# A change to a kernel

A Trainium2 kernel in Tile. Each change is traced through the code before it is run; then its result is given, and at the end why.

## The inputs

From the reference program:

~~~python
D_MODEL = 1024
BATCH = 1
SEQ = 256
DEPTH = 2
N_MIXERS = 2
N_CONV_LAYERS = (DEPTH + 1) // 2
N_MLA_LAYERS = DEPTH // 2
N_DENSE_LAYERS = (DEPTH + 1) // 2
N_MOE_LAYERS = DEPTH // 2
CONV_WIDTH = 3
N_HEADS = 8
QK_NOPE_DIM = 128
QK_ROPE_DIM = 64
QK_HEAD_DIM = QK_NOPE_DIM + QK_ROPE_DIM
V_HEAD_DIM = 128
Q_LORA_RANK = 384
KV_LORA_RANK = 256
ROPE_THETA = 10000.0
Q_BLOCK = 128
D_FF_DENSE = 2816
N_EXPERTS = 8
TOP_K = 2
D_FF_EXPERT = 2048
EPS = 1e-6
DEPTH_2 = 1
HEAD_DIM = 64
A_Q_HEADS = 8
A_KV_HEADS = 2
A_GROUP = A_Q_HEADS // A_KV_HEADS
B_HEADS = 4
B_V_DIM = 2 * HEAD_DIM
A_Q = A_Q_HEADS * HEAD_DIM
A_KV = A_KV_HEADS * HEAD_DIM
B_QK = B_HEADS * 2 * HEAD_DIM
B_V = B_HEADS * B_V_DIM
MIX_WIDTH = A_Q + B_V
IN_WIDTH = A_Q + 2 * A_KV + 2 * B_QK + B_V
D_FF = 4 * D_MODEL
GRID_W = 64
REL_BUCKETS = 32
REL_MAX_DIST = 128
_drawn_inputs = setup_inputs
def setup_inputs(seed=0):
    out = dict(first_inputs(seed))
    for name, value in second_inputs(seed + 1).items():
        if name != "x":
            out[name + "_2"] = value
    return out
def setup_inputs(seed=0):
    import zlib
    import numpy as np
    out = dict(_drawn_inputs(seed))
    spreads = {}
    factors = {'mla_q_a_norm': 8.0,
     'mla_kv_a_norm': 5.695,
     'mla_q_norm': 8.0,
     'mla_k_norm': 7.214,
     'a_q_norm_g_2': 8.0,
     'a_k_norm_g_2': 8.0,
     'b_k_norm_g_2': 10.461,
     'lambda_q1_2': 8.717,
     'lambda_k2_2': 24.414,
     'b_q_norm_g_2': 2.696,
     'b_subln_g_2': 5.709,
     'mlp_norm_g_2': 2.717}
    for name, (base, spread) in spreads.items():
        noise = np.random.default_rng([zlib.crc32(name.encode()), seed]).standard_normal(out[name].shape)
        drawn = base * np.exp(spread * noise) if base else spread * noise
        out[name] = __import__('jax').numpy.asarray(drawn.astype(out[name].dtype))
    for name, factor in factors.items():
        out[name] = (out[name] * factor).astype(out[name].dtype)
    return out
~~~

## The kernel

This version passes the check below. Parts that the changes do not touch are left out, as marked.

~~~python
import math
from contextlib import ExitStack
import numpy as np
import concourse.bass as bass
import concourse.tile as tile
from concourse import mybir
from concourse._compat import with_exitstack
F32 = mybir.dt.float32
F32R = mybir.dt.float32r
BF16 = mybir.dt.bfloat16
I32 = mybir.dt.int32
AF = mybir.ActivationFunctionType
OP = mybir.AluOpType
AX = mybir.AxisListType
P = 128
T = 256
D = 1024
KD = D // P
EPS = 1e-6
NEG = float(np.finfo(np.float32).min)
H, NOPE, ROPE, QK, DV = 8, 128, 64, 192, 128
QL, KL = 384, 256
FF = 2816
E, FE = 8, 2048
FF2 = 4096
LAMBDA_INIT = 0.8 - 0.6 * math.exp(-0.3 * 0)
RAW_BUFS = 8
UNIT_BUFS = 4
AHEAD = 2
IN_ORDER = (512, 0, 768, 1280, 256, 1024, 1536, 1792, 2048)
OUT_ORDER = (0, 512, 256, 768)
@with_exitstack
def block_kernel(ctx: ExitStack, tc: tile.TileContext, i, out):
    nc = tc.nc
    const = ctx.enter_context(tc.tile_pool(name="const", bufs=1))
    small = ctx.enter_context(tc.tile_pool(name="small", bufs=2))
    raws = ctx.enter_context(tc.tile_pool(name="raws", bufs=RAW_BUFS))
    units = ctx.enter_context(tc.tile_pool(name="units", bufs=UNIT_BUFS))
    acts = ctx.enter_context(tc.tile_pool(name="acts", bufs=2))
    hts = ctx.enter_context(tc.tile_pool(name="hts", bufs=2))
    psum = ctx.enter_context(tc.tile_pool(name="psum", bufs=8, space=bass.MemoryType.PSUM))
    dram = ctx.enter_context(tc.tile_pool(name="dram", bufs=1, space=bass.MemoryType.DRAM))
    def bank(name="bank"):
        return psum.tile([P, 512], F32, tag="b", name=name)
    def mm(o, lhsT, rhs, start, stop):
        nc.tensor.matmul(o, lhsT, rhs, start=start, stop=stop)
    def blocks(n, width=P):
        return [slice(k * width, (k + 1) * width) for k in range(n)]
    x = const.tile([P, 2, D], F32, name="x")
    for t in range(2):
        nc.sync.dma_start(x[:, t], i["x"][0, t * P : (t + 1) * P, :])
    def load(src, a, b):
        t = raws.tile([P, 2048], F32, tag="raw", name="raw")
        v = t[:, : a * b].rearrange("p (a b) -> p a b", a=a)
        nc.sync.dma_start(v, src.rearrange("(a p) b -> p a b", p=P))
        return v
    def split(v):
        a, b = v.shape[1], v.shape[2]
        hi = units.tile([P, 1024], F32R, tag="hi", name="w_hi")
        lo = units.tile([P, 1024], F32R, tag="lo", name="w_lo")
        hv = hi[:, : a * b].rearrange("p (a b) -> p a b", a=a)
        lv = lo[:, : a * b].rearrange("p (a b) -> p a b", a=a)
        nc.scalar.copy(hv, v)
        nc.vector.tensor_tensor(lv, v, hv.bitcast(F32), op=OP.subtract)
        return hv, lv
    def rows_of(w, order=None):
        for c in order or range(0, w.shape[0], 256):
            v = load(w[c : c + 256, :], 2, D)
            for k in range(2):
                yield split(v[:, k : k + 1])
    def columns_of(w):
        for c in range(0, w.shape[1], 256):
            v = load(w[:, c : c + 256], KD, 256)
            for fs in blocks(2):
                yield split(v[:, :, fs])
    def widths(n):
        return [min(512, n - c) // P for c in range(0, n, 512)]
# ... lines 78 to 90 left out
    def weight_parts():
        w = i["conv_w_in"][0]
        upper = [columns_of(w[:, g * D : (g + 1) * D]) for g in (1, 2, 0)]
        for _ in range(0, KD, 2):
# ... lines 95 to 104 left out
        for p, (qs, ks) in enumerate(zip(blocks(4, 384), blocks(4, 512))):
# ... lines 106 to 113 left out
        for e in range(E):
            for cs in blocks(FE // 512, 512):
# ... lines 116 to 120 left out
                if lower is not None:
                    for _ in range(4):
                        yield next(lower)
                if cs.start == 0:
                    lower = rows_of(i["moe_w_down"][0][e])
        yield from lower
# ... lines 127 to 134 left out
    ready = []
    def get():
        while len(ready) <= AHEAD:
            ready.append(next(stream, None))
        return ready.pop(0)
    def hilo(hi, lo, src, scale=None):
        if scale is None:
            nc.scalar.copy(hi, src)
            nc.vector.tensor_tensor(lo, src, hi.bitcast(F32), op=OP.subtract)
        else:
            nc.scalar.activation(hi, src, AF.Copy, scale=scale)
            nc.vector.scalar_tensor_tensor(lo, src, scale, hi.bitcast(F32), op0=OP.mult, op1=OP.subtract)
    def mm3(o, a_hi, a_lo, w_hi, w_lo, start, stop):
        mm(o, a_hi, w_hi, start, False)
        mm(o, a_lo, w_hi, False, False)
        mm(o, a_hi, w_lo, False, stop)
    def proj_T(h):
        o = bank().rearrange("p (f t) -> p f t", f=2)
        for f in range(2):
            hi, lo = get()
            for k in range(KD):
                mm(o[:, f], hi[:, k], h[0][:, k], k == 0, False)
                mm(o[:, f], hi[:, k], h[1][:, k], False, False)
            for k in range(KD):
                mm(o[:, f], lo[:, k], h[0][:, k], False, k == KD - 1)
        return o
    def new_acc():
        return [[bank("acc") for _ in range(2)] for _ in range(2)]
    def down(acc, parts, first=False, last=False):
        def one(t, n, a, k, w, start, stop):
            ts, ns = slice(t * P, (t + 1) * P), slice(n * 512, (n + 1) * 512)
            mm3(acc[t][n], a[0][:, k, ts], a[1][:, k, ts], w[0][:, 0, ns], w[1][:, 0, ns], start, stop)
        plain = parts[:-2] if last else parts
        for a, k in plain:
            w = get()
            for t in range(2):
                for n in range(2):
                    one(t, n, a, k, w, first, False)
            first = False
        if last:
            ws = [get() for _ in range(2)]
            for t in range(2):
                for n in range(2):
                    for (a, k), w in zip(parts[-2:], ws):
                        one(t, n, a, k, w, False, w is ws[1])
    ident = const.tile([P, P], F32, name="ident")
    nc.gpsimd.memset(ident, 1.0)
    nc.gpsimd.affine_select(ident, ident, pattern=[[-1, P]], base=0, channel_multiplier=1,
                            compare_op=OP.is_equal, fill=0.0)
    mhalf = const.tile([P, 32], F32, name="mhalf")
    nc.vector.memset(mhalf, -0.5)
    def row_bcast(pool, src, n, name, **kw):
        t = pool.tile([P, n], F32, name=name, **kw)
        nc.scalar.dma_start(t, bass.AP(tensor=src.tensor, offset=src.offset, ap=[[0, P], [1, n]]))
        return t
    gain_rows = iter([i["norm_mix"][0], i["norm_ffn"][0], i["norm_mix"][1], i["norm_ffn"][1],
                      i["attn_norm_g_2"][0], i["mlp_norm_g_2"][0]])
    def next_gain():
        src = next(gain_rows, None)
        return None if src is None else row_bcast(acts, src, D, "gain", bufs=1)
    gain = [next_gain()]
    cols = const.tile([P, 64], F32, name="cols")
    col_of = {}
    def columns(pool):
        rows = pool.tile([P, P], F32, name="rows")
        nc.vector.memset(rows, 0.0)
        r = 0
        for name, src, n in (
            ("cw0", i["conv_w"][0, 0], 8), ("cw1", i["conv_w"][0, 1], 8), ("cw2", i["conv_w"][0, 2], 8),
            ("qa", i["mla_q_a_norm"][0], 3), ("kva", i["mla_kv_a_norm"][0], 2),
            ("gq", i["mla_q_norm"][0][0:NOPE], 1), ("gk", i["mla_k_norm"][0][0:NOPE], 1),
            ("sub", i["b_subln_g_2"][0], 1), ("bq", i["b_q_norm_g_2"][0], 1), ("bk", i["b_k_norm_g_2"][0], 1),
        ):
            if name in ("bq", "bk"):
                for s in blocks(2, 64):
                    nc.scalar.dma_start(rows[r : r + 1, s], src.rearrange("(r p) -> r p", r=1))
            else:
                nc.scalar.dma_start(rows[r : r + n, :], src.rearrange("(r p) -> r p", p=P))
            col_of[name] = (r, n)
            r += n
        b = bank()
        nc.tensor.transpose(b[:, :P], rows, ident)
        nc.vector.tensor_copy(cols, b[:, :64])
        nc.vector.tensor_tensor(col("gk"), col("gk"), col("gq"), op=OP.mult)
        nc.vector.tensor_tensor(col("bk"), col("bk"), col("bq"), op=OP.mult)
        nc.vector.tensor_scalar(col("sub"), col("sub"), 1.0 - LAMBDA_INIT, None, op0=OP.mult)
    def col(name):
        r0, n = col_of[name]
        return cols[:, r0 : r0 + n]
    def power(ms, m):
        rs = small.tile([P, 32], F32, name="rs")
        nc.gpsimd.tensor_tensor(rs[:, :m], ms, mhalf[:, :m], op=OP.pow)
        return rs[:, :m]
    def norm(acc=None):
        hi = hts.tile([P, KD, T], F32R, tag="hT_hi", name="hT_hi")
        lo = hts.tile([P, KD, T], F32R, tag="hT_lo", name="hT_lo")
        xn = acts.tile([P, 2, D], F32, tag="xn", name="xn", bufs=1)
        g = gain[0]
        rs = []
        for t in range(2):
            ss = small.tile([P, 2], F32, name="ss")
            for n, ns in enumerate(blocks(2, 512)):
                if acc is not None:
                    nc.vector.tensor_tensor(x[:, t, ns], x[:, t, ns], acc[t][n], op=OP.add)
                nc.scalar.activation(xn[:, t, ns], x[:, t, ns], AF.Square, accum_out=ss[:, n : n + 1])
            ms = small.tile([P, 1], F32, name="ms")
            nc.vector.tensor_scalar(ms, ss[:, 0:1], ss[:, 1:2], 1.0 / D, op0=OP.add, op1=OP.mult)
            nc.vector.tensor_scalar(ms, ms, EPS, None, op0=OP.add)
            rs.append(power(ms, 1))
        for t, ts in enumerate(blocks(2)):
            for n, ns in enumerate(blocks(2, 512)):
                nc.vector.scalar_tensor_tensor(xn[:, t, ns], x[:, t, ns], rs[t], g[:, ns], op0=OP.mult, op1=OP.mult)
                b = bank()
                v = b.rearrange("p (k t) -> p k t", k=4)
                for k, ks in enumerate(blocks(8)[4 * n : 4 * n + 4]):
                    nc.tensor.transpose(v[:, k], xn[:, t, ks], ident)
                hilo(hi[:, 4 * n : 4 * n + 4, ts], lo[:, 4 * n : 4 * n + 4, ts], v)
        gain[0] = next_gain()
        return (hi, lo), xn
    def transposed(src, n, g):
        hi = hts.tile([P, n, T], F32R, tag="hT_hi", name="hT_hi")
        lo = hts.tile([P, n, T], F32R, tag="hT_lo", name="hT_lo")
        for k0 in range(0, n, 2):
            v = bank().rearrange("p (k t) -> p k t", k=2)
            m = min(2, n - k0)
            for k in range(k0, k0 + m):
                for t, ts in enumerate(blocks(2)):
                    nc.tensor.transpose(v[:, k - k0, ts], src[:, t, k * P : (k + 1) * P], ident)
            for k in range(k0, k0 + m):
                hilo(hi[:, k], lo[:, k], v[:, k - k0], g[:, k : k + 1])
        return hi, lo
    mla_tab = const.tile([P, 2, 4, 64], F32, name="mla_tab")
    axial_tab = const.tile([P, 2, 4, 64], F32, name="axial_tab")
    causal = const.tile([P, 384], F32, name="causal")
    lam = const.tile([P, 2], F32, name="lam")
    nlam = const.tile([P, 1], F32, name="nlam")
    wide_d = dram.tile([P, 4, 512], F32, name="wide_d")
    def mla_tables(pool):
        invf = row_bcast(pool, i["c_invf"], 32, "invf")
        posi = pool.tile([P, 2], I32, name="posi")
# ... lines 275 to 277 left out
        posf = pool.tile([P, 2], F32, name="posf")
        nc.vector.tensor_copy(posf, posi)
        angles = pool.tile([P, 2, 2, 32], F32, name="angles")
# ... lines 281 to 283 left out
        turns = pool.tile([P, 2, 32], F32, name="turns")
        whole = pool.tile([P, 2, 32], I32, name="whole")
# ... lines 286 to 293 left out
        over = pool.tile([P, 2, 32], F32, name="over")
# ... lines 295 to 303 left out
        sines = pool.tile([P, 2, 2, 32], F32, name="sines")
        nc.scalar.activation(sines, angles, AF.Sin)
        sin, cos = sines[:, 0], sines[:, 1]
        nsin = pool.tile([P, 2, 32], F32, name="nsin")
# ... lines 308 to 317 left out
    def axial_tables(pool):
        axc = pool.tile([P, 2, 64], F32, name="axc")
        axs = pool.tile([P, 2, 64], F32, name="axs")
# ... lines 321 to 331 left out
    def bias_rows(pool):
        rb = pool.tile([32, 4], F32, name="rb")
        nc.scalar.dma_start(rb, i["rel_bias_2"])
        onehot = pool.tile([32, 512], F32, name="onehot")
        nc.scalar.dma_start(onehot, i["c_bucket"])
        wide = pool.tile([4, 512], F32, name="wide")
        b = bank()
        mm(b[:4], rb, onehot, True, True)
        nc.vector.tensor_copy(wide, b[:4])
        nc.scalar.dma_start(wide_d.rearrange("p h c -> h p c"), wide[:, None, :].to_broadcast([4, P, 512]))
    def lambda_sums(pool):
        lams = [row_bcast(pool, i[f"lambda_{n}_2"][0], 64, f"lam_{n}") for n in ("q1", "k1", "q2", "k2")]
        lj = pool.tile([P, 64], F32, name="lj")
        for s in range(2):
            nc.vector.scalar_tensor_tensor(lj, lams[2 * s], 1.0, lams[2 * s + 1], op0=OP.mult, op1=OP.mult,
                                           accum_out=lam[:, s : s + 1])
    def negated_lambda():
        nc.scalar.activation(lam, lam, AF.Exp)
        nc.vector.tensor_tensor(nlam, lam[:, 1:2], lam[:, 0:1], op=OP.subtract)
        nc.vector.tensor_scalar(nlam, nlam, -LAMBDA_INIT, None, op0=OP.add)
    with tc.tile_pool(name="conv", bufs=2) as cp, tc.tile_pool(name="tables", bufs=1) as tp:
        h, _ = norm()
        y = [hts.tile([P, KD, T], F32R, tag=f"hT_{s}", name=f"y_{s}") for s in ("hi", "lo")]
        for f0 in range(0, KD, 2):
            pc = proj_T(h)
            c_sb = cp.tile([P, 2, T], F32, name="c_sb")
# ... lines 358 to 361 left out
            v = cp.tile([P, 2, T + 2], F32, name="v")
            nc.vector.memset(v[:, :, 0:2], 0.0)
            nc.vector.tensor_tensor(v[:, :, 2:], c_sb, pu, op=OP.mult)
            cv = cp.tile([P, 2, T], F32, name="cv")
            for f in range(2):
                cw = [col(f"cw{k}")[:, f0 + f : f0 + f + 1] for k in range(3)]
                nc.vector.tensor_scalar(cv[:, f], v[:, f, 0:T], cw[0], None, op0=OP.mult)
                for k in (1, 2):
                    nc.vector.scalar_tensor_tensor(cv[:, f], v[:, f, k : k + T], cw[k], cv[:, f],
                                                   op0=OP.mult, op1=OP.add)
            pb = proj_T(h)
            yv = cp.tile([P, 2, T], F32, name="yv")
# ... lines 374 to 376 left out
        acc = new_acc()
        down(acc, [(y, k) for k in range(KD)], True, True)
    def ffn(n_ff, make):
        acc, waiting = None, []
        sizes = widths(n_ff)
        for n, size in enumerate(sizes + [0]):
            made = [make() for _ in range(size // 2)]
            if n:
                acc = acc or new_acc()
                down(acc, waiting, n == 1, n == len(sizes))
            waiting = [(a, k) for a in made for k in range(2)]
        return acc
    def new_parts(pool, shape):
        return [pool.tile(shape, F32R, name=f"a_{s}") for s in ("hi", "lo")]
    h, _ = norm(acc)
    with tc.tile_pool(name="parts0", bufs=4) as parts:
        def gated():
            pg = proj_T(h)
            sg = acts.tile([P, 2, T], F32, tag="sg", name="sg")
            nc.scalar.activation(sg, pg, AF.Silu)
            pu = proj_T(h)
            nc.vector.tensor_tensor(sg, sg, pu, op=OP.mult)
            a = new_parts(parts, [P, 2, T])
            hilo(a[0], a[1], sg)
            return a
        acc = ffn(FF, gated)
    h, _ = norm(acc)
    with tc.tile_pool(name="mla", bufs=1) as mp, tc.tile_pool(name="heads", bufs=2) as hp:
        negated_lambda()
        acc = new_acc()
        cut = ((0, QL), (QL, KL + ROPE))
        for k in range(0, KD, 2):
            ws = [get(), get()]
            for t, ts in enumerate(blocks(2)):
                for n, (c, width) in enumerate(cut):
                    cs = slice(c, c + width)
                    for j, w in enumerate(ws):
                        mm3(acc[t][n][:, :width], h[0][:, k + j, ts], h[1][:, k + j, ts], w[0][:, 0, cs], w[1][:, 0, cs],
                            k + j == 0, k + j == KD - 1)
        room = acts.tile([P, 2, D], F32, tag="xn", name="room", bufs=1)
        cq, ckv, junk = room[:, :, :QL], room[:, :, QL : QL + KL], room[:, :, QL + KL :]
        ss = mp.tile([P, 4], F32, name="ss4")
        ms = mp.tile([P, 4], F32, name="ms4")
        kr = mp.tile([P, 2, ROPE], F32, name="kr")
        ssr = mp.tile([P, 2], F32, name="ssr")
        for t in range(2):
            nc.scalar.activation(cq[:, t], acc[t][0][:, :QL], AF.Square, accum_out=ss[:, 2 * t : 2 * t + 1])
            nc.scalar.activation(ckv[:, t], acc[t][1][:, :KL], AF.Square, accum_out=ss[:, 2 * t + 1 : 2 * t + 2])
            nc.vector.tensor_scalar(ms[:, 2 * t : 2 * t + 1], ss[:, 2 * t : 2 * t + 1], 1.0 / QL, EPS,
                                    op0=OP.mult, op1=OP.add)
            nc.vector.tensor_scalar(ms[:, 2 * t + 1 : 2 * t + 2], ss[:, 2 * t + 1 : 2 * t + 2], 1.0 / KL, EPS,
                                    op0=OP.mult, op1=OP.add)
            rs = power(ms[:, 2 * t : 2 * t + 2], 2)
            nc.vector.tensor_scalar(cq[:, t], acc[t][0][:, :QL], rs[:, 0:1], None, op0=OP.mult)
# ... lines 431 to 434 left out
        for t in range(2):
            nc.scalar.activation(junk[:, t, :ROPE], kr[:, t], AF.Square, accum_out=ssr[:, t : t + 1])
        nc.vector.tensor_scalar(ssr, ssr, 1.0 / QK, EPS, op0=OP.mult, op1=OP.add)
        def rotate(dst, src, tab, n, tmp):
            a, b = (v[:, None, :].to_broadcast([P, n, 64]) for v in tab)
            nc.vector.tensor_tensor(tmp, src, a, op=OP.mult)
            nc.vector.tensor_tensor(dst[:, :, 0:32], src[:, :, 32:64], b[:, :, 0:32], op=OP.mult)
            nc.vector.tensor_tensor(dst[:, :, 32:64], src[:, :, 0:32], b[:, :, 32:64], op=OP.mult)
            nc.gpsimd.tensor_tensor(dst, dst, tmp, op=OP.add)
        kr1 = mp.tile([P, 2, 1, ROPE], F32, name="kr1")
        krt = mp.tile([P, 1, ROPE], F32, name="krt")
        for t in range(2):
            rotate(kr1[:, t], kr[:, t, None, :], (mla_tab[:, t, 2], mla_tab[:, t, 3]), 1, krt)
        oT = [hts.tile([P, H, T], F32R, tag=f"hT_{s}", name=f"o_{s}") for s in ("hi", "lo")]
        def two_heads(p):
            wa, wb, wc = get(), get(), get()
            bq, bkv = [bank() for _ in range(2)], [bank() for _ in range(2)]
            for t, ts in enumerate(blocks(2)):
# ... lines 453 to 459 left out
            ss = hp.tile([P, 8], F32, name="ss8")
            junk = hp.tile([P, QK], F32, name="junk")
            for t in range(2):
                for hh in range(2):
                    c = 2 * t + hh
                    nc.scalar.activation(junk, qv[t][:, hh], AF.Square, accum_out=ss[:, c : c + 1])
                    nc.scalar.activation(junk[:, :NOPE], kv[t][:, hh, :NOPE], AF.Square, accum_out=ss[:, 4 + c : 5 + c])
            yield
            nc.vector.tensor_scalar(ss[:, 0:4], ss[:, 0:4], QK * EPS, None, op0=OP.add)
            for t in range(2):
                cs = slice(4 + 2 * t, 6 + 2 * t)
                nc.vector.tensor_scalar(ss[:, cs], ss[:, cs], 1.0 / QK, ssr[:, t : t + 1], op0=OP.mult, op1=OP.add)
            r = hp.tile([P, 8], F32, name="r8")
            nc.gpsimd.tensor_tensor(r, ss, mhalf[:, :8], op=OP.pow)
            q_sb = hp.tile([P, 2, 384], F32, name="q_sb")
            k_sb = hp.tile([P, 2, 384], F32, name="k_sb")
            v_sb = hp.tile([P, 2, 2, DV], F32, name="v_sb")
            tmp = hp.tile([P, 2, 2, ROPE], F32, name="tmp")
# ... lines 478 to 488 left out
            qT = hp.tile([P, 3, T], F32, name="qT")
            kT = hp.tile([P, 3, T], F32, name="kT")
# ... lines 491 to 503 left out
            for hh in range(2):
# ... lines 505 to 509 left out
                s = hp.tile([P, 384], F32, name="s", bufs=4)
                mx = hp.tile([P, 2], F32, name="mx", bufs=4)
                sm = hp.tile([P, 2], F32, name="sm", bufs=4)
# ... lines 513 to 527 left out
            for s, sm in probs:
# ... lines 529 to 531 left out
                pT = hp.tile([P, 384], F32, name="pT", bufs=4)
# ... lines 533 to 540 left out
        def advance(tasks):
            for task in list(tasks):
                if next(task, tasks) is tasks:
                    tasks.remove(task)
# ... lines 545 to 555 left out
        down(acc, [(oT, k) for k in range(4, 8)], False, True)
    with tc.tile_pool(name="moe", bufs=1) as ep, tc.tile_pool(name="parts1", bufs=3) as parts:
        slots = ep.tile([P, T], F32, name="slots")
        nc.gpsimd.iota(slots, pattern=[[1, T]], base=-4096, channel_multiplier=0, allow_small_or_imprecise_dtypes=True)
        pos = ep.tile([P, 2, E], F32, name="pos")
        gate = ep.tile([P, 2, E], F32, name="gate")
        most_i = ep.tile([P, 1], I32, name="most_i")
        h_hi = ep.tile([P, 2, D], F32R, name="h_hi")
        h_lo = ep.tile([P, 2, D], F32R, name="h_lo")
        with tc.tile_pool(name="route", bufs=1) as rp:
            wr = rp.tile([P, KD, E], F32, name="wr")
            nc.scalar.dma_start(wr, i["moe_router"][0].rearrange("(k p) e -> p k e", p=P))
            zero = rp.tile([P, 1, 1], F32, name="zero")
            nc.gpsimd.memset(zero, 0.0)
            wr_hi = rp.tile([P, KD, P], F32R, name="wr_hi")
            wr_lo = rp.tile([P, KD, P], F32R, name="wr_lo")
# ... lines 572 to 574 left out
            ones = rp.tile([P, P], BF16, name="ones")
            nc.gpsimd.memset(ones, 1.0)
            before = rp.tile([P, P], BF16, name="before")
            nc.gpsimd.affine_select(before, ones, pattern=[[1, P]], base=0, channel_multiplier=-1,
                                    compare_op=OP.is_gt, fill=0.0)
            lower = rp.tile([P, 2, E, E], F32, name="lower")
# ... lines 581 to 589 left out
            lT_sb = rp.tile([E, T], F32, name="lT_sb")
# ... lines 591 to 595 left out
            lg = rp.tile([P, 2, E], F32, name="lg")
            nc.vector.tensor_copy(lg, pl)
            gt = rp.tile([P, 2, E, E], F32, name="gt")
            eq = rp.tile([P, 2, E, E], F32, name="eq")
# ... lines 600 to 605 left out
            rank = rp.tile([P, 2, E], F32, name="rank")
            nc.vector.tensor_reduce(rank, gt, axis=AX.X, op=OP.add)
            sel = rp.tile([P, 2, E], F32, name="sel")
            nc.vector.tensor_scalar(sel, rank, 2.0, None, op0=OP.is_lt)
            selb = rp.tile([P, 2, E], BF16, name="selb")
# ... lines 611 to 618 left out
            most = rp.tile([P, 1], F32, name="most")
            nc.vector.tensor_reduce(most, pp[:, 2], axis=AX.X, op=OP.max)
            nc.vector.tensor_copy(most_i, most)
            def gates():
                mx = rp.tile([P, 2], F32, name="mxe")
                nc.vector.tensor_reduce(mx, lg, axis=AX.X, op=OP.max, negate=True)
                sm = rp.tile([P, 2, 2], F32, name="sme")
                for t in range(2):
                    nc.scalar.activation(gate[:, t], lg[:, t], AF.Exp, bias=mx[:, t : t + 1],
                                         accum_out=sm[:, 0, t : t + 1])
                nc.vector.reciprocal(sm[:, 0], sm[:, 0])
                for t in range(2):
                    nc.vector.scalar_tensor_tensor(gate[:, t], gate[:, t], sm[:, 0, t : t + 1], sel[:, t],
                                                   op0=OP.mult, op1=OP.mult)
                nc.vector.tensor_reduce(sm[:, 1], gate, axis=AX.X, op=OP.add)
                nc.vector.reciprocal(sm[:, 1], sm[:, 1])
                for t in range(2):
                    nc.vector.tensor_scalar(gate[:, t], gate[:, t], sm[:, 1, t : t + 1], None, op0=OP.mult)
            def choice(e0):
                pick = ep.tile([P, 2, 2, P], F32R, name="pick", bufs=2)
                for t in range(2):
                    nc.vector.tensor_tensor(pick[:, t], slots[:, None, :P].to_broadcast([P, 2, P]),
                                            pos[:, t, e0 : e0 + 2, None].to_broadcast([P, 2, P]), op=OP.is_equal)
                return pick
            pick = choice(0)
            nc.vector.tensor_tensor(h_lo, xn, h_hi.bitcast(F32), op=OP.subtract)
            gates()
        def gather(pick):
            hi = hts.tile([P, KD, T], F32R, tag="hT_hi", name="x_hi")
            lo = hts.tile([P, KD, T], F32R, tag="hT_lo", name="x_lo")
            for src, dst, copy in ((h_hi, hi, nc.scalar.copy), (h_lo, lo, nc.vector.tensor_copy)):
                for k0 in range(0, KD, 2):
                    v = bank().rearrange("p (k s) -> p k s", k=2)
                    for k in range(2):
                        ks = slice((k0 + k) * P, (k0 + k + 1) * P)
                        for t in range(2):
                            mm(v[:, k], src[:, t, ks], pick[:, t].rearrange("p e s -> p (e s)"), t == 0, t == 1)
                    copy(dst[:, k0 : k0 + 2], v)
            return hi, lo
        def placing(pick, e):
            put = ep.tile([P, T], F32R, name="put", bufs=2)
            gslot = ep.tile([P, 1], F32, name="gslot", bufs=2)
            b = bank()
            for t, ts in enumerate(blocks(2)):
                nc.tensor.transpose(b[:, ts], pick[:, t, e % 2].bitcast(F32), ident)
            for t in range(2):
                mm(b[:, T : T + 1], pick[:, t, e % 2].bitcast(F32), gate[:, t, e : e + 1], t == 0, t == 1)
            nc.scalar.copy(put, b[:, :T])
            nc.vector.tensor_copy(gslot, b[:, T : T + 1])
            return put, gslot
        def wide(xe):
            b = bank()
            for k0 in range(0, KD, 2):
                w = get()
                for k in range(2):
                    mm3(b, xe[0][:, k0 + k], xe[1][:, k0 + k], w[0][:, k], w[1][:, k], k0 + k == 0, k0 + k == KD - 1)
            return b
        def gated_y(place, yb):
            y = acts.tile([P, 2, D], F32R, tag="xn", name="y", bufs=1)
            for n, ns in enumerate(blocks(2, 512)):
                hilo(y[:, 0, ns], y[:, 1, ns], yb[n], place[1])
            return place[0], y
        def scatter(put, y):
            for n, ns in enumerate(blocks(2, 512)):
                for t, ts in enumerate(blocks(2)):
                    b = bank()
                    mm(b, put[:, ts], y[:, 0, ns], True, False)
                    mm(b, put[:, ts], y[:, 1, ns], False, True)
                    nc.vector.tensor_tensor(x[:, t, ns], x[:, t, ns], b, op=OP.add)
        NC = FE // 512
        pair = gather(pick)
        a = yb = place = done = None
        for g in range(E * NC + 1):
            e, c = divmod(g, NC)
            if g < E * NC:
                xe = [v[:, :, blocks(2)[e % 2]] for v in pair]
                if c == 0:
                    new_place = placing(pick, e)
                bg = wide(xe)
                sg = acts.tile([P, 512], F32, tag="sg", name="sg")
                nc.scalar.activation(sg, bg, AF.Silu)
                bu = wide(xe)
                nc.vector.tensor_tensor(sg, sg, bu, op=OP.mult)
            if done is not None:
                scatter(*done)
                done = None
            if g:
                c0 = (g - 1) % NC
                if c0 == 0:
                    yb = [bank("yb") for _ in range(2)]
                for k in range(4):
                    w = get()
                    for n, ns in enumerate(blocks(2, 512)):
                        mm3(yb[n], a[0][:, k], a[1][:, k], w[0][:, 0, ns], w[1][:, 0, ns],
                            c0 + k == 0, c0 == NC - 1 and k == 3)
                if c0 == NC - 1:
                    done = gated_y(place, yb)
            if g < E * NC:
                if c == 0:
                    place = new_place
                if c == NC - 1 and e % 2 == 1 and e + 1 < E:
                    pick = choice(e + 1)
                    pair = gather(pick)
                bt = bank()
                for fs in blocks(4):
                    nc.tensor.transpose(bt[:, fs], sg[:, fs], ident)
                a = new_parts(parts, [P, 4, P])
                hilo(a[0], a[1], bt.rearrange("p (f s) -> p f s", f=4))
        scatter(*done)
        wg_all, wu_all, wd_all = (i[f"moe_w_{n}"][0] for n in ("gate", "up", "down"))
        n_most = nc.values_load(most_i[0:1, 0:1], min_val=0, max_val=T)
        with tc.If(n_most > P), tc.tile_pool(name="rest", bufs=1) as rp:
            pick2 = rp.tile([P, 2, P], F32, name="pick2")
            put2 = rp.tile([P, T], F32, name="put2")
            g2 = rp.tile([P, 1], F32, name="g2")
            def streamed(src):
                w = rp.tile([P, 512], F32, name="w", bufs=2)
                nc.sync.dma_start(w, src)
                return w
            for e in range(E):
                for t in range(2):
                    nc.vector.tensor_tensor(pick2[:, t], slots[:, P:T], pos[:, t, e : e + 1].to_broadcast([P, P]),
                                            op=OP.is_equal)
                room = acts.tile([P, 2, D], F32, tag="xn", name="room", bufs=1)
                x2 = room[:, 0].rearrange("p (k s) -> p k s", k=KD)
                y2 = room[:, 1]
                b = bank()
                for t, ts in enumerate(blocks(2)):
                    nc.tensor.transpose(b[:, ts], pick2[:, t], ident)
                nc.vector.tensor_copy(put2, b[:, :T])
                b = bank()
                for t in range(2):
                    mm(b[:, 0:1], pick2[:, t], gate[:, t, e : e + 1], t == 0, t == 1)
                nc.vector.tensor_copy(g2, b[:, 0:1])
                for k0 in range(0, KD, 4):
                    v = bank().rearrange("p (k s) -> p k s", k=4)
                    for k in range(4):
                        ks = slice((k0 + k) * P, (k0 + k + 1) * P)
                        for t in range(2):
                            mm(v[:, k], h_hi[:, t, ks].bitcast(F32), pick2[:, t], t == 0, False)
                            mm(v[:, k], h_lo[:, t, ks].bitcast(F32), pick2[:, t], False, t == 1)
                    nc.vector.tensor_copy(x2[:, k0 : k0 + 4], v)
                yb = [bank("yb") for _ in range(2)]
                for c, cs in enumerate(blocks(NC, 512)):
                    both = []
                    for w_all in (wg_all, wu_all):
                        b = bank()
                        for k, ks in enumerate(blocks(KD)):
                            mm(b, x2[:, k], streamed(w_all[e][ks, cs]), k == 0, k == KD - 1)
                        both.append(b)
                    sg = acts.tile([P, 512], F32, tag="sg", name="sg")
                    nc.scalar.activation(sg, both[0], AF.Silu)
                    nc.vector.tensor_tensor(sg, sg, both[1], op=OP.mult)
                    bt = bank()
                    for fs in blocks(4):
                        nc.tensor.transpose(bt[:, fs], sg[:, fs], ident)
                    a2 = parts.tile([P, 4, P], F32, tag="a_hi", name="a2")
                    nc.vector.tensor_copy(a2, bt.rearrange("p (f s) -> p f s", f=4))
                    for f in range(4):
                        for n, ns in enumerate(blocks(2, 512)):
                            mm(yb[n], a2[:, f], streamed(wd_all[e][c * 512 + f * P : c * 512 + (f + 1) * P, ns]),
                               c + f == 0, c == NC - 1 and f == 3)
                for n, ns in enumerate(blocks(2, 512)):
                    nc.vector.tensor_scalar(y2[:, ns], yb[n], g2, None, op0=OP.mult)
                for t, ts in enumerate(blocks(2)):
                    for ns in blocks(2, 512):
                        b = bank()
                        mm(b, put2[:, ts], y2[:, ns], True, True)
                        nc.vector.tensor_tensor(x[:, t, ns], x[:, t, ns], b, op=OP.add)
    h, _ = norm()
    with tc.tile_pool(name="two", bufs=1) as bp, tc.tile_pool(name="heads2", bufs=2) as hp:
        bias = acts.tile([P, 2, 4, T], F32, tag="xn", name="bias", bufs=1)
        for t in range(2):
            nc.scalar.dma_start(
                bias[:, t],
                bass.AP(tensor=wide_d.tensor, offset=wide_d.offset + 255 - t * P, ap=[[2047, P], [512, 4], [1, T]]))
        aqT = bp.tile([P, 4, T], F32, name="aqT")
        akT = bp.tile([P, 2, T], F32, name="akT")
        bqT = bp.tile([P, 4, T], F32, name="bqT")
        bkT = bp.tile([P, 4, T], F32, name="bkT")
        va = bp.tile([P, 2, P], F32, name="va")
        vb = bp.tile([P, 2, 512], F32, name="vb")
        raq = bp.tile([P, 2, 2, 4], F32, name="raq")
        rbq = bp.tile([P, 2, 2, 4], F32, name="rbq")
        mT = [hts.tile([P, KD, T], F32R, tag=f"hT_{s}", name=f"m_{s}") for s in ("hi", "lo")]
        def columns_in():
            o = bank().rearrange("p (t c) -> p t c", t=2)
            ws = (get(), get())
            for t, ts in enumerate(blocks(2)):
                for k in range(KD):
                    w = ws[k // 4]
                    mm3(o[:, t], h[0][:, k, ts], h[1][:, k, ts], w[0][:, k % 4], w[1][:, k % 4], k == 0, k == KD - 1)
            return o
        def square_sums(v, n):
            sq = hp.tile([P, 2, n, 64], F32, name="sq", bufs=1)
            nc.scalar.activation(sq, v, AF.Square)
            ss = hp.tile([P, 2, n], F32, name="ss64")
            nc.vector.tensor_reduce(ss, sq, axis=AX.X, op=OP.add)
            return ss
        def power_of(dst, ss, a, b):
            nc.vector.tensor_scalar(ss, ss, a, b, op0=OP.mult, op1=OP.add)
            n = ss.shape[2]
            nc.gpsimd.tensor_tensor(dst, ss, mhalf[:, : 2 * n].rearrange("p (t h) -> p t h", t=2), op=OP.pow)
        def rotate2(dst, src, tab, n):
            tmp = hp.tile([P, 2, n, 64], F32, name="tmp2", bufs=1)
            for t in range(2):
                nc.vector.tensor_tensor(tmp[:, t], src[:, t], axial_tab[:, t, tab, None, :].to_broadcast([P, n, 64]),
                                        op=OP.mult)
                sv = axial_tab[:, t, tab + 1].rearrange("p (a s d) -> p a s d", a=2, s=2)
                dv, xv = (z[:, t].rearrange("p h (a s d) -> p h a s d", a=2, s=2) for z in (dst, src))
                for s in range(2):
                    nc.vector.tensor_tensor(dv[:, :, :, s], xv[:, :, :, 1 - s],
                                            sv[:, None, :, s].to_broadcast([P, n, 2, 16]), op=OP.mult)
            nc.gpsimd.tensor_tensor(dst, dst, tmp, op=OP.add)
        def turn(dst, y, copy):
            v = bank().rearrange("p (j t) -> p j t", j=2)
            for t, ts in enumerate(blocks(2)):
                for j in range(2):
                    nc.tensor.transpose(v[:, j, ts], y[:, t, j], ident)
            copy(dst, v)
        def keys_a():
# ... lines 840 to 844 left out
            rs = hp.tile([P, 2, 2], F32, name="rs2")
            power_of(rs, ss, 1.0 / 64, EPS)
            y = hp.tile([P, 2, 2, 64], F32, name="yk", bufs=1)
            rotate2(y, v, 2, 2)
            yd = hp.tile([P, 2, 2, 2, 64], F32, name="yd", bufs=1)
# ... lines 850 to 853 left out
        def queries_a(u):
            o = columns_in()
            v = o.rearrange("p t (h d) -> p t h d", h=4)
            ss = square_sums(v, 4)
            yield
            power_of(raq[:, u], ss, 1.0, 64 * EPS)
            y = hp.tile([P, 2, 4, 64], F32, name="yq")
            rotate2(y, v, 0, 4)
            yield
            turn(aqT[:, 2 * u : 2 * u + 2], y.rearrange("p t (j c) d -> p t j (c d)", j=2), nc.vector.tensor_copy)
        def queries_b(u):
            o = columns_in()
            v = o.rearrange("p t (h d) -> p t h d", h=4)
            ss = square_sums(v, 4)
            y = hp.tile([P, 2, 256], F32, name="yq")
            nc.scalar.copy(y, o)
            yield
            power_of(rbq[:, u], ss, 1.0, 64 * EPS)
            yield
            turn(bqT[:, 2 * u : 2 * u + 2], y.rearrange("p t (j c) -> p t j c", j=2), nc.vector.tensor_copy)
        def keys_b(u):
            o = columns_in()
            v = o.rearrange("p t (h d) -> p t h d", h=4)
            ss = square_sums(v, 4)
            yield
            rs = hp.tile([P, 2, 4], F32, name="rs4")
            power_of(rs, ss, 1.0 / 64, EPS)
            y = hp.tile([P, 2, 4, 64], F32, name="yq")
            nc.vector.tensor_tensor(y, v, rs[:, :, :, None].to_broadcast([P, 2, 4, 64]), op=OP.mult)
            yield
            turn(bkT[:, 2 * u : 2 * u + 2], y.rearrange("p t (j c) d -> p t j (c d)", j=2),
                 lambda d, s: nc.scalar.activation(d, s, AF.Copy, scale=col("bk")))
        def values_b(u):
            o = columns_in()
            nc.scalar.copy(vb[:, :, u * 256 : (u + 1) * 256], o)
            yield
        def scores(qT, kT, j, jk):
            res = [bank().rearrange("p (t k) -> p t k", t=2) for _ in range(2)]
            for t, ts in enumerate(blocks(2)):
                for c, rows in enumerate(blocks(2, 64)):
                    mm(res[c][:, t], qT[rows, j, ts], kT[rows, jk], True, True)
            return res
        def turned(s, copy):
            v = bank().rearrange("p (k q) -> p k q", k=2)
            for t, ts in enumerate(blocks(2)):
                for k, ks in enumerate(blocks(2)):
                    nc.tensor.transpose(v[:, k, ts], s[:, t, ks], ident)
            pT = hp.tile([P, 2, T], F32, name="pT", bufs=3)
            copy(pT, v)
            return pT
        def heads_a(j):
            probs = []
            for c, b in enumerate(scores(aqT, akT, j, j // 2)):
                s = hp.tile([P, 2, T], F32, name="s", bufs=5)
                rq = raq[:, j // 2, :, 2 * (j % 2) + c]
                mx = hp.tile([P, 2], F32, name="mx", bufs=4)
                nc.vector.tensor_reduce(mx, b, axis=AX.X, op=OP.max, negate=True)
                nc.vector.tensor_tensor(mx, mx, rq, op=OP.mult)
                sm = hp.tile([P, 2], F32, name="sm", bufs=4)
# ... lines 913 to 929 left out
        def heads_b(hh):
            probs = []
            for c, b in enumerate(scores(bqT, bkT, hh, hh)):
                s = hp.tile([P, 2, T], F32, name="s", bufs=5)
                rq = rbq[:, hh // 2, :, 2 * (hh % 2) + c]
                mx = hp.tile([P, 2], F32, name="mx", bufs=4)
                sm = hp.tile([P, 2], F32, name="sm", bufs=4)
# ... lines 937 to 959 left out
            ss = hp.tile([P, 2], F32, name="ssb")
            mb = hp.tile([P, 2, P], F32, name="mb")
# ... lines 962 to 964 left out
            rs = hp.tile([P, 2], F32, name="rsb")
# ... lines 966 to 972 left out
        at = {0: [keys_a()], 1: [queries_a(0)], 2: [queries_b(0)], 3: [keys_b(0), heads_a(0)],
              4: [queries_a(1), heads_a(1)], 5: [queries_b(1), heads_b(0)], 6: [keys_b(1), heads_b(1)],
              7: [values_b(0), heads_a(2)], 8: [values_b(1), heads_a(3), heads_b(2)], 9: [heads_b(3)]}
# ... lines 976 to 985 left out
        down(acc, [(mT, k) for k in (6, 7)], False, True)
    h, _ = norm(acc)
    with tc.tile_pool(name="parts2", bufs=4) as parts:
        def squared():
            pu = proj_T(h)
            r = acts.tile([P, 2, T], F32, tag="sg", name="sg")
            nc.scalar.activation(r, pu, AF.Relu)
            nc.vector.tensor_tensor(r, r, r, op=OP.mult)
            a = new_parts(parts, [P, 2, T])
            hilo(a[0], a[1], r)
            return a
        acc = ffn(FF2, squared)
    for t in range(2):
        for n, ns in enumerate(blocks(2, 512)):
# ... lines 1000 to 1019 left out
_INS = [
# ... lines 1021 to 1026 left out
def kernel(**inputs):
# ... lines 1028 to 1032 left out
    for name, a in given.items():
        arrays[f"in_{name}_dram"] = a
        aps[name] = nc.dram_tensor(f"in_{name}_dram", a.shape, mybir.dt.from_np(a.dtype), kind="ExternalInput").ap()
    out = nc.dram_tensor("out_0_dram", (1, T, D), F32, kind="ExternalOutput").ap()
# ... lines 1037 to 1041 left out
~~~

## The check

Each version is built for the chip and then run in the instruction-level simulator with its race detector on. The run must end, and the outputs must be finite and agree with the reference within bounds. A version can fail by a data race, a semaphore race, a deadlock, NaN or inf, wrong values, a read of memory that it has not written, or a refusal by the build. The simulator fills memory that was never written with NaN and refuses most reads of bytes that still belong to an earlier tile. Tile gives a tile its slot at its first write; tiles of one tag take their slots in the order in which the code first writes them, while other ready work may be reordered; a deadlock over slots is found when the kernel is built.

## Change 1, to the kernel above

~~~diff
--- before.py
+++ after.py
@@ -183,6 +183,8 @@
                             compare_op=OP.is_equal, fill=0.0)
     mhalf = const.tile([P, 32], F32, name="mhalf")
     nc.vector.memset(mhalf, -0.5)
+    warm = const.tile([P, 1], F32, name="warm")
+    nc.scalar.activation(warm, mhalf[:, 0:1], AF.Square)
     def row_bcast(pool, src, n, name, **kw):
         t = pool.tile([P, n], F32, name=name, **kw)
         nc.scalar.dma_start(t, bass.AP(tensor=src.tensor, offset=src.offset, ap=[[0, P], [1, n]]))
@@ -405,8 +407,8 @@
         negated_lambda()
         acc = new_acc()
         cut = ((0, QL), (QL, KL + ROPE))
-        for k in range(0, KD, 2):
-            ws = [get(), get()]
+        for k in range(0, KD, 4):
+            ws = [get() for _ in range(4)]
             for t, ts in enumerate(blocks(2)):
                 for n, (c, width) in enumerate(cut):
                     cs = slice(c, c + width)
@@ -686,6 +688,67 @@
                     mm(b, put[:, ts], y[:, 1, ns], False, True)
                     nc.vector.tensor_tensor(x[:, t, ns], x[:, t, ns], b, op=OP.add)
         NC = FE // 512
+        def the_rest():
+            wg_all, wu_all, wd_all = (i[f"moe_w_{n}"][0] for n in ("gate", "up", "down"))
+            n_most = nc.values_load(most_i[0:1, 0:1], min_val=0, max_val=T)
+            with tc.If(n_most > P), tc.tile_pool(name="rest", bufs=1) as rp:
+                pick2 = rp.tile([P, 2, P], F32, name="pick2")
+                put2 = rp.tile([P, T], F32, name="put2")
+                g2 = rp.tile([P, 1], F32, name="g2")
+                def streamed(src):
+                    w = rp.tile([P, 512], F32, name="w", bufs=2)
+                    nc.sync.dma_start(w, src)
+                    return w
+                for e in range(E):
+                    for t in range(2):
+                        nc.vector.tensor_tensor(pick2[:, t], slots[:, P:T], pos[:, t, e : e + 1].to_broadcast([P, P]),
+                                                op=OP.is_equal)
+                    room = acts.tile([P, 2, D], F32, tag="xn", name="room", bufs=1)
+                    x2 = room[:, 0].rearrange("p (k s) -> p k s", k=KD)
+                    y2 = room[:, 1]
+                    b = bank()
+                    for t, ts in enumerate(blocks(2)):
+                        nc.tensor.transpose(b[:, ts], pick2[:, t], ident)
+                    nc.vector.tensor_copy(put2, b[:, :T])
+                    b = bank()
+                    for t in range(2):
+                        mm(b[:, 0:1], pick2[:, t], gate[:, t, e : e + 1], t == 0, t == 1)
+                    nc.vector.tensor_copy(g2, b[:, 0:1])
+                    for k0 in range(0, KD, 4):
+                        v = bank().rearrange("p (k s) -> p k s", k=4)
+                        for k in range(4):
+                            ks = slice((k0 + k) * P, (k0 + k + 1) * P)
+                            for t in range(2):
+                                mm(v[:, k], h_hi[:, t, ks].bitcast(F32), pick2[:, t], t == 0, False)
+                                mm(v[:, k], h_lo[:, t, ks].bitcast(F32), pick2[:, t], False, t == 1)
+                        nc.vector.tensor_copy(x2[:, k0 : k0 + 4], v)
+                    yb = [bank("yb") for _ in range(2)]
+                    for c, cs in enumerate(blocks(NC, 512)):
+                        both = []
+                        for w_all in (wg_all, wu_all):
+                            b = bank()
+                            for k, ks in enumerate(blocks(KD)):
+                                mm(b, x2[:, k], streamed(w_all[e][ks, cs]), k == 0, k == KD - 1)
+                            both.append(b)
+                        sg = acts.tile([P, 512], F32, tag="sg", name="sg")
+                        nc.scalar.activation(sg, both[0], AF.Silu)
+                        nc.vector.tensor_tensor(sg, sg, both[1], op=OP.mult)
+                        bt = bank()
+                        for fs in blocks(4):
+                            nc.tensor.transpose(bt[:, fs], sg[:, fs], ident)
+                        a2 = parts.tile([P, 4, P], F32, tag="a_hi", name="a2")
+                        nc.vector.tensor_copy(a2, bt.rearrange("p (f s) -> p f s", f=4))
+                        for f in range(4):
+                            for n, ns in enumerate(blocks(2, 512)):
+                                mm(yb[n], a2[:, f], streamed(wd_all[e][c * 512 + f * P : c * 512 + (f + 1) * P, ns]),
+                                   c + f == 0, c == NC - 1 and f == 3)
+                    for n, ns in enumerate(blocks(2, 512)):
+                        nc.vector.tensor_scalar(y2[:, ns], yb[n], g2, None, op0=OP.mult)
+                    for t, ts in enumerate(blocks(2)):
+                        for ns in blocks(2, 512):
+                            b = bank()
+                            mm(b, put2[:, ts], y2[:, ns], True, True)
+                            nc.vector.tensor_tensor(x[:, t, ns], x[:, t, ns], b, op=OP.add)
         pair = gather(pick)
         a = yb = place = done = None
         for g in range(E * NC + 1):
@@ -702,6 +765,8 @@
             if done is not None:
                 scatter(*done)
                 done = None
+                if e == 2:
+                    the_rest()
             if g:
                 c0 = (g - 1) % NC
                 if c0 == 0:
@@ -725,66 +790,6 @@
                 a = new_parts(parts, [P, 4, P])
                 hilo(a[0], a[1], bt.rearrange("p (f s) -> p f s", f=4))
         scatter(*done)
-        wg_all, wu_all, wd_all = (i[f"moe_w_{n}"][0] for n in ("gate", "up", "down"))
-        n_most = nc.values_load(most_i[0:1, 0:1], min_val=0, max_val=T)
-        with tc.If(n_most > P), tc.tile_pool(name="rest", bufs=1) as rp:
-            pick2 = rp.tile([P, 2, P], F32, name="pick2")
-            put2 = rp.tile([P, T], F32, name="put2")
-            g2 = rp.tile([P, 1], F32, name="g2")
-            def streamed(src):
-                w = rp.tile([P, 512], F32, name="w", bufs=2)
-                nc.sync.dma_start(w, src)
-                return w
-            for e in range(E):
-                for t in range(2):
-                    nc.vector.tensor_tensor(pick2[:, t], slots[:, P:T], pos[:, t, e : e + 1].to_broadcast([P, P]),
-                                            op=OP.is_equal)
-                room = acts.tile([P, 2, D], F32, tag="xn", name="room", bufs=1)
-                x2 = room[:, 0].rearrange("p (k s) -> p k s", k=KD)
-                y2 = room[:, 1]
-                b = bank()
-                for t, ts in enumerate(blocks(2)):
-                    nc.tensor.transpose(b[:, ts], pick2[:, t], ident)
-                nc.vector.tensor_copy(put2, b[:, :T])
-                b = bank()
-                for t in range(2):
-                    mm(b[:, 0:1], pick2[:, t], gate[:, t, e : e + 1], t == 0, t == 1)
-                nc.vector.tensor_copy(g2, b[:, 0:1])
-                for k0 in range(0, KD, 4):
-                    v = bank().rearrange("p (k s) -> p k s", k=4)
-                    for k in range(4):
-                        ks = slice((k0 + k) * P, (k0 + k + 1) * P)
-                        for t in range(2):
-                            mm(v[:, k], h_hi[:, t, ks].bitcast(F32), pick2[:, t], t == 0, False)
-                            mm(v[:, k], h_lo[:, t, ks].bitcast(F32), pick2[:, t], False, t == 1)
-                    nc.vector.tensor_copy(x2[:, k0 : k0 + 4], v)
-                yb = [bank("yb") for _ in range(2)]
-                for c, cs in enumerate(blocks(NC, 512)):
-                    both = []
-                    for w_all in (wg_all, wu_all):
-                        b = bank()
-                        for k, ks in enumerate(blocks(KD)):
-                            mm(b, x2[:, k], streamed(w_all[e][ks, cs]), k == 0, k == KD - 1)
-                        both.append(b)
-                    sg = acts.tile([P, 512], F32, tag="sg", name="sg")
-                    nc.scalar.activation(sg, both[0], AF.Silu)
-                    nc.vector.tensor_tensor(sg, sg, both[1], op=OP.mult)
-                    bt = bank()
-                    for fs in blocks(4):
-                        nc.tensor.transpose(bt[:, fs], sg[:, fs], ident)
-                    a2 = parts.tile([P, 4, P], F32, tag="a_hi", name="a2")
-                    nc.vector.tensor_copy(a2, bt.rearrange("p (f s) -> p f s", f=4))
-                    for f in range(4):
-                        for n, ns in enumerate(blocks(2, 512)):
-                            mm(yb[n], a2[:, f], streamed(wd_all[e][c * 512 + f * P : c * 512 + (f + 1) * P, ns]),
-                               c + f == 0, c == NC - 1 and f == 3)
-                for n, ns in enumerate(blocks(2, 512)):
-                    nc.vector.tensor_scalar(y2[:, ns], yb[n], g2, None, op0=OP.mult)
-                for t, ts in enumerate(blocks(2)):
-                    for ns in blocks(2, 512):
-                        b = bank()
-                        mm(b, put2[:, ts], y2[:, ns], True, True)
-                        nc.vector.tensor_tensor(x[:, t, ns], x[:, t, ns], b, op=OP.add)
     h, _ = norm()
     with tc.tile_pool(name="two", bufs=1) as bp, tc.tile_pool(name="heads2", bufs=2) as hp:
         bias = acts.tile([P, 2, 4, T], F32, tag="xn", name="bias", bufs=1)
~~~

### Trace

1. The hunks in order.
 - Hunk 1 adds `warm` ([P, 1] F32, `const`) and one ScalarE Square that reads `mhalf[:, 0:1]`.
 - Hunk 2 turns the MLA down-projection loop from steps of 2 with two `get()` into steps of 4 with four; it touches tags `hi` and `lo` and the banks of `acc`.
 - Hunk 3 defines `the_rest()`, which holds the overflow block in a function: tags `xn`, `sg`, `a_hi`, `b`, the pool `rest`, and `x`.
 - Hunk 4 calls it under `if e == 2:` after a scatter.
 - Hunk 5 removes the inline block after the last scatter.

2. `warm`: its input comes from `nc.vector.memset(mhalf, -0.5)`, printed just before, over all 32 columns. Tile orders VectorE's write before ScalarE's read. Both operands are F32 in SBUF and start at partition 0, so the instruction is legal. Nothing reads `warm`, so its value cannot reach an output.

3. Space for `warm`: 32 bytes after padding. The tightest printed section is `two`.
 - `const`: 8192 + 512 + 128 + 256 + 2048 + 2048 + 1536 + 32 + 32 + 32 = 14816.
 - `small` 384, `raws` 65536, `units` 32768, `acts` 4096 + 8192 + 4096 = 16384, `hts` 32768. Common sum: 162656.
 - `two`: 4096·4 + 2048 + 1024 + 128 = 19584.
 - `heads2`: `sq` 2048, `tmp2` 2048, `yk` 1024, `yd` 2048, `yq` 4096, `pT` 6144, `s` 10240, `mb` 2048, small tiles 576; 30272.
 - Total 212512 against about 208 KiB, the usable size the Trainium skill's SBUF page gives for trn2. About 300 bytes stay free.
 - Parts of `heads_a` and `heads_b` are left out and could hold further tiles; the printed lines fit. This is a small residual risk.

4. Hunk 2, indices: k = 0 takes j = 0..3, and k = 4 reaches k + j = 7. `start` is set at k + j = 0 and `stop` at 7, once for each of the four banks. Eight units are taken in the same stream order, so unit k + j still meets `h[0][:, k + j, ts]`. Each group has its own bank, so no `start` clears another group's bits.

5. Hunk 2, slots: can four held units plus the look-ahead deadlock on `UNIT_BUFS = 4`? `get()` fills `ready` to 3 and pops one, leaving two. After four calls, units 0..3 are held, and the splits of 4 and 5 are already written in the code: six units for four slots.
 Unit 4's copy needs a slot freed by unit 0. Unit 0's readers are matmuls over units 0..3, `h` and `acc`. Units 0..3 fit in exactly four slots, all of whose earlier users come before in the code. No matmul of this group needs anything from the splits of 4 or 5.

6. Could those splits hold up ScalarE or VectorE so that PE starves? The splits of 0..3 precede them within each tag, and `h` was finished by `norm(acc)`. The matmuls free units 0..3 only in the last pass (t = 1, n = 1), after which 4 and 5 are written. For k = 4 the next four calls add 6..9; units 4..7 occupy the four slots and 8 and 9 wait likewise. The chain ends at matmuls that wait on nothing later; it costs overlap, not progress.

7. Call count: `done` is set where (g − 1) % 4 = 3, so at g = 4, 8, ..., 32. It is consumed at g = 5, 9, 13, ...; there e = 1, 2, 3. Only g = 9 has e = 2 (divmod(9, 4) = (2, 1)). The block is emitted exactly once. The final `scatter(*done)` after the loop stays.

8. Names: does the inner `for e in range(E)` or `yb`, `sg`, `c` clobber the outer loop? They are assigned inside `def the_rest()`, hence local. `NC` is set on the line before the function; `parts`, `slots`, `pos`, `gate`, `h_hi`, `h_lo`, `most_i` come from the enclosing code and were written before the first `gather`. `gates()` and `most_i` ran in the `route` block. Nothing in the expert loop writes them again.

9. Tag `xn`, one buffer: at g = 8 `gated_y` wrote `y`; at g = 9 `scatter(*done)` reads it for the last time, and only then does `the_rest` take `room`. The next `gated_y` is at g = 12. The single slot passes in code order with no holder across the block.

10. Tag `sg`, two buffers: the outer `sg` of g = 9 is written before the call and read after it by `nc.tensor.transpose(bt[:, fs], sg[:, fs], ident)`. That keeps one slot through the `If`. The block writes 32 further `sg` tiles. Slots come from a free pool, and each inner tile is dead after its four transposes, so the other slot serves all 32. Inside, the tile of c = 1 waits only for transposes of c = 0.

11. Tag `a_hi`, three buffers: the outer `a` from g = 8 is read after the call, at `mm3(yb[n], a[0][:, k], ...)`. One slot is held, two remain for `a2`. `a_lo` is not used inside.

12. PSUM: expert 1's `yb` was read by `gated_y` at g = 8; `bg`, `bu` and the scatter banks are read before the call; the new `yb` at g = 9 (c0 = 0) is allocated after it. No bank is held. The block needs `yb` (2), `both` (2) and a `bt`: five of eight.

13. Weights across the `If`: do units before it need releases after it? By then both `wide(xe)` calls have used their units; `ready` holds two split units, and two slots are free. Raw loads ahead are set in lines partly left out (`weight_parts`); on the printed lines loads are taken lazily by `next`.

14. Pool `rest`: 1024 + 1024 + 32 + 4096 bytes, opened after `route` closed, with the same `moe` and `parts1` pools around it as before. No growth.

15. Values: each write to `x` is an add, and the block covers slots P:T for every expert, independent of the loop's slots 0:P. Moving it changes only rounding order. Experts 2 to 7 gather from `h_hi` and `h_lo`, not `x`, so the earlier update does not reach them. `norm()` follows everything.

16. Weighing: no certain fault was found. The riskiest access is the outer `sg` held over an `If` that cycles the same tag; two buffers and free-pool allocation close it. Next are the six units over four slots, closed by matmuls that need only the first four, and the roughly 300 spare bytes. The forecast is that the version passes.

Verdict before the run: it passes the check (chance of passing: 88 in 100).

### Result

The version deadlocked.

~~~text
DeadlockException: Deadlock detected!
Tile gain_12621 (needed by I-12622, InstDMACopy from kernel.py::190) is waiting for a slot of tag 'gain' (without tag= or offset=, a tile's tag is its name) of pool 'acts' (bufs=1); all of that tag's slots are held by gain_4143.
Tile pick_11209 (needed by I-11210, InstTensorTensor from kernel.py::642) is waiting for a slot of tag 'pick' (without tag= or offset=, a tile's tag is its name) of pool 'moe' (bufs=2); all of that tag's slots are held by pick_5425, pick_9924.
Tile w_hi_8996 (needed by I-8998, InstTensorCopy from kernel.py::63) is waiting for a slot of tag 'hi' of pool 'units' (bufs=4); all of that tag's slots are held by w_hi_5719, w_hi_5729, w_hi_8974, w_hi_8984.
Tile sg_5876 (needed by I-5770, BassTileConditionalBlock from kernel.py::694) is waiting for a slot of tag 'sg' (without tag= or offset=, a tile's tag is its name) of pool 'acts' (bufs=2); only 1 of that tag's slots is held (by sg_5692), but this control-flow block can't start until as many are free as its body uses.
Tile raw_9194 (needed by I-9195, InstDMACopy from kernel.py::55) is waiting for a slot of tag 'raw' (without tag= or offset=, a tile's tag is its name) of pool 'raws' (bufs=8); all of that tag's slots are held by raw_8994, raw_9026, raw_9048, raw_9073, raw_9095, raw_9118, raw_9140, raw_9172.
If the tiles on a line above must be live at the same time, raise bufs= for their tag or give some of them another tag.
  line 1042, in kernel: with tile.TileContext(nc) as tc:
~~~

## Trying a fix

The `sg` line says that the conditional block at kernel.py::694 cannot start: one of two slots is held by sg_5692, and the block waits until as many are free as its body uses. Hunk 4 calls `the_rest()` at g = 9, after `sg = acts.tile(...)` and before `nc.tensor.transpose(bt[:, fs], sg[:, fs], ident)`. The outer tile cannot be released before the block, which takes `sg` 32 times and so evidently counts both slots. Step 10 gave it one. The gain, pick, hi and raw lines are later work queued behind. `a2` has the same slip: it shares `a_hi` (three slots) with the `a` of g = 8, read after the call. The block needs its own tags. Private tiles in `rest` keep the call in place; extra `bufs` might only raise the body's count.

~~~diff
--- before.py
+++ after.py
@@ -731,5 +731,5 @@
                                 mm(b, x2[:, k], streamed(w_all[e][ks, cs]), k == 0, k == KD - 1)
                             both.append(b)
-                        sg = acts.tile([P, 512], F32, tag="sg", name="sg")
+                        sg = rp.tile([P, 512], F32, name="sg_rest")
                         nc.scalar.activation(sg, both[0], AF.Silu)
                         nc.vector.tensor_tensor(sg, sg, both[1], op=OP.mult)
@@ -737,5 +737,5 @@
                         for fs in blocks(4):
                             nc.tensor.transpose(bt[:, fs], sg[:, fs], ident)
-                        a2 = parts.tile([P, 4, P], F32, tag="a_hi", name="a2")
+                        a2 = rp.tile([P, 4, P], F32, name="a2")
                         nc.vector.tensor_copy(a2, bt.rearrange("p (f s) -> p f s", f=4))
                         for f in range(4):
~~~

The block then shares only `xn` and `b` with its surroundings, and neither has a holder across the call. One buffer each for `sg_rest` and `a2` suffices, since each chunk's readers come before the next write. `rest` grows from 6176 to 10272 bytes; with 162656 common, 23776 in `moe` and 12288 in `parts1` the total is 208992 of about 208 KiB. What remains is a fault behind the deadlock, such as the early block's order against the loop. Chance of passing: 87 in 100.

The patched version passed the check.

The run confirms that the call can stay where hunk 4 put it once the block's `sg` and `a2` tiles are its own; the patched version was not run on a chip. The patch cures the fault for the check. It gives up 4096 bytes and, in the block, the second `sg` buffer and the other `a_hi` slots. No run tested the `a2` line alone, so its need is not proven.

## Why change 1 failed

The deciding rule stands in the message: a control-flow block "can't start until as many are free as its body uses". It applies to each tag that the body takes from a pool shared with code outside. A tile that is written before the block, is not used in it and is last read by an instruction that has to come behind it keeps its slot out of that count for as long as the block waits.

In the kernel before the change the block stood after the loop and the last `scatter(*done)`, where no outer `sg` or `a` still awaited a reader.

On a chip. The build stops while the instructions are being ordered, so no program exists and nothing reaches a chip.

The trace in hindsight. Step 10 went wrong. It saw that the outer `sg` "keeps one slot through the `If`" and closed with "the other slot serves all 32". That assumed slots inside the block are taken one by one as the inner tiles die, which holds for plain code. Tile schedules an `If` as one discrete unit that cannot interleave with code outside, so its slots had to be asked of the block as a whole: body demand against slots free at entry. The printed two buffers, the 32 inner tiles and the later transposes put that question before the run.

Step 11 repeats the assumption with "two remain for `a2`". The message does not list `a_hi`, and no run left `a2` in that tag with the `sg` fault cured, so a stall there is likely only. Step 12 counts banks the same way, by tiles live at once ("five of eight"), which is not the demand that the rule asks about; it did no harm, since by its own account no bank is held across the call.

Step 16 ranked the right access as the riskiest and closed it by the same unproved allocation. Its other two risks, the six units over four slots and the roughly 300 spare bytes, caused no failure: the patched version keeps both and passes.

To carry over. When a control-flow block such as a `tc.If` stands between a tile's write and its last read, list every tag that the body shares with tiles live across it; by the message, the block starts only when as many slots of that tag are free as its body uses.
